# A change to a kernel

A Trainium2 kernel in Tile. Each change is traced through the code before it is run; then its result is given, and at the end why.

## The inputs

From the reference program:

~~~python
D_MODEL = 1024
BATCH = 1
SEQ = 1024
DEPTH = 2
D_MIX = D_MODEL
N_MIXERS = 4
D_GROUP = D_MIX // N_MIXERS
MLA_HEADS = 4
MLA_Q_RANK = D_MODEL // 4
MLA_KV_RANK = D_MODEL // 8
MLA_NOPE = 64
MLA_ROPE = 32
MLA_V = D_GROUP // MLA_HEADS
ROPE_THETA = 10000.0
CONV_WIDTH = 3
CONV_CH = D_GROUP
POOL_WINDOWS = (2, 4, 8, 16)
POOL_GROUPS = len(POOL_WINDOWS)
POOL_CH = D_GROUP // POOL_GROUPS
SWA_HEADS = 4
SWA_KV_HEADS = 2
SWA_HEAD_DIM = D_GROUP // SWA_HEADS
SWA_WINDOW = 128
BLOCK = 128
D_FF = -(-8 * D_MODEL // (3 * 256)) * 256
RMS_EPS = 1e-6
IN_SPLITS = (MLA_Q_RANK, MLA_KV_RANK, MLA_ROPE,
             CONV_CH, CONV_CH, CONV_CH,
             D_GROUP,
             SWA_HEADS * SWA_HEAD_DIM,
             SWA_KV_HEADS * SWA_HEAD_DIM,
             SWA_KV_HEADS * SWA_HEAD_DIM)
D_IN = sum(IN_SPLITS)
kernel_name = "hybrid_parallel_mla_conv_pool_swa"
_drawn_inputs = setup_inputs
def setup_inputs(seed: int = 0) -> dict:
    key = jax.random.key(seed)
    ks = jax.random.split(key, 17)
    f32 = jnp.float32
    def dense(k, shape, fan_in):
        return jax.random.normal(k, shape, f32) * fan_in ** -0.5
    def gain(k, shape):
        return 1.0 + 0.05 * jax.random.normal(k, shape, f32)
    return {
        "x": jax.random.normal(ks[0], (BATCH, SEQ, D_MODEL), f32),
        "attn_norm": gain(ks[1], (DEPTH, D_MODEL)),
        "w_in": dense(ks[2], (DEPTH, D_MODEL, D_IN), D_MODEL),
        "mla_q_norm": gain(ks[3], (DEPTH, MLA_Q_RANK)),
        "w_uq": dense(ks[4], (DEPTH, MLA_Q_RANK, MLA_HEADS * (MLA_NOPE + MLA_ROPE)), MLA_Q_RANK),
        "mla_kv_norm": gain(ks[5], (DEPTH, MLA_KV_RANK)),
        "w_ukv": dense(ks[6], (DEPTH, MLA_KV_RANK, MLA_HEADS * (MLA_NOPE + MLA_V)), MLA_KV_RANK),
        "conv_w": dense(ks[7], (DEPTH, CONV_WIDTH, CONV_CH), CONV_WIDTH),
        "pool_w": dense(ks[8], (DEPTH, POOL_GROUPS, POOL_CH, POOL_CH), POOL_CH),
        "pool_scale": gain(ks[9], (DEPTH, D_GROUP)),
        "swa_sinks": 0.5 * jax.random.normal(ks[10], (DEPTH, SWA_HEADS), f32),
        "mix_norm": gain(ks[11], (DEPTH, D_MIX)),
        "w_o": dense(ks[12], (DEPTH, D_MIX, D_MODEL), D_MIX),
        "ffn_norm": gain(ks[13], (DEPTH, D_MODEL)),
        "w_gate_up": dense(ks[14], (DEPTH, D_MODEL, 2 * D_FF), D_MODEL),
        "w_down": dense(ks[15], (DEPTH, D_FF, D_MODEL), D_FF),
        "final_norm": gain(ks[16], (D_MODEL,)),
    }
def setup_inputs(seed=0):
    import zlib
    import numpy as np
    out = dict(_drawn_inputs(seed))
    spreads = {}
    factors = {'mla_q_norm': 2.682}
    for name, (base, spread) in spreads.items():
        noise = np.random.default_rng([zlib.crc32(name.encode()), seed]).standard_normal(out[name].shape)
        drawn = base * np.exp(spread * noise) if base else spread * noise
        out[name] = __import__('jax').numpy.asarray(drawn.astype(out[name].dtype))
    for name, factor in factors.items():
        out[name] = (out[name] * factor).astype(out[name].dtype)
    return out
~~~

## The kernel

This version passes the check below. Parts that the changes do not touch are left out, as marked.

~~~python
import math
from collections import deque
from contextlib import ExitStack
import numpy as np
import concourse.bass as bass
import concourse.tile as tile
from concourse import mybir
from concourse._compat import with_exitstack
F32 = mybir.dt.float32
F32R = mybir.dt.float32r
AF = mybir.ActivationFunctionType
ALU = mybir.AluOpType
AX = mybir.AxisListType
P = 128
D = 1024
S = 1024
L = 2
HT = 512
NK = D // P
# ... lines 20 to 22 left out
HEADS = 4
NOPE = 64
EPS = 1e-6
# ... lines 26 to 29 left out
PC_ATTN, PC_FFN, PC_MIX, PC_QN, PC_KVN, PC_CONV, PC_PS, PC_SINK = 0, 8, 16, 24, 26, 27, 33, 35
# ... lines 31 to 33 left out
class Slots:
# ... lines 35 to 38 left out
    def half(self):
        if self.halves:
            return self.halves.popleft()
        i = self.pairs.popleft()
        self.halves.append(i + 1)
        return i
    def pair(self):
        return self.pairs.popleft()
    def free(self, i):
        if i ^ 1 in self.halves:
            self.halves.remove(i ^ 1)
            self.pairs.append(i & ~1)
        else:
            self.halves.append(i)
    def free_pair(self, i):
        self.pairs.append(i)
    def ap(self, i):
        return self.t[:, i, :]
    def ap2(self, i):
        return self.t[:, i : i + 2, :].rearrange("p a b -> p (a b)")
@with_exitstack
def trunk_kernel(ctx: ExitStack, tc: tile.TileContext, ins, out):
    nc = tc.nc
    act, dve, pe, pool, sp = nc.scalar, nc.vector, nc.tensor, nc.gpsimd, nc.sync
    cpool = ctx.enter_context(tc.tile_pool(name="const", bufs=1))
    wpool = ctx.enter_context(tc.tile_pool(name="w", bufs=2))
    tpool = ctx.enter_context(tc.tile_pool(name="tmp", bufs=6))
    spool = ctx.enter_context(tc.tile_pool(name="small", bufs=16))
    psum = ctx.enter_context(tc.tile_pool(name="ps", bufs=1, space=bass.MemoryType.PSUM))
    dpool = ctx.enter_context(tc.tile_pool(name="dram", bufs=1, space=bass.MemoryType.DRAM))
    arena_r = cpool.tile([P, N_R, HT], F32R, name="arena_r")
    arena_f = cpool.tile([P, N_F, HT], F32, name="arena_f")
    R, F = Slots(arena_r, N_R), Slots(arena_f, N_F)
    def rd(ap):
        return ap.bitcast(F32)
    cst = cpool.tile([P, CC_N], F32, name="cst")
    sp.dma_start(cst, ins["const"])
    par = cpool.tile([P, L * PC_N + NK], F32, name="par")
    sp.dma_start(par, ins["params"])
    ident = cst[:, CC_ID : CC_ID + P]
    ones_r = cpool.tile([P, P], F32R, name="ones_r")
# ... lines 80 to 87 stand in the diff
        if tag == "wide":
            tag = wide[0]
            wide.rotate(-1)
        return psum.tile([P, HT], F32, name=f"ps_{tag}", tag=tag, bufs=PS_BUFS[tag])
    def tmp():
        return tpool.tile([P, HT], F32, name="t2", tag="t2")
    def small(n):
        return spool.tile([P, n], F32, name=f"sm{n}", tag=f"sm{n}")
    def weights(src, n):
        raw = wpool.tile([P, 2 * HT], F32, name="wraw", tag="wraw")
        sp.dma_start(raw[:, :n], src)
        hi = wpool.tile([P, 2 * HT], F32R, name="whi", tag="whi")
        lo = wpool.tile([P, 2 * HT], F32R, name="wlo", tag="wlo")
# ... lines 101 to 106 stand in the diff
            pe.matmul(o, wh, rh, start=start and k == 0, stop=False)
            pe.matmul(o, wh, rl, start=False, stop=False)
            pe.matmul(o, wl, rh, start=False, stop=stop and k == n - 1)
    def split(hi, lo, f, gain=None):
        if gain is None:
            act.copy(hi, f)
            dve.tensor_tensor(out=lo, in0=f, in1=rd(hi), op=ALU.subtract)
        else:
            act.activation(hi, f, AF.Copy, scale=gain)
            dve.scalar_tensor_tensor(
                out=lo, in0=f, scalar=gain, in1=rd(hi), op0=ALU.mult, op1=ALU.subtract
            )
    def half_split(f, gain=None):
        h, l = R.half(), R.half()
        split(R.ap(h), R.ap(l), f, gain)
        return h, l
    class SumSq:
        def __init__(self):
            self.acc = [None, None]
        def add(self, t, f):
            if self.acc[t] is None:
                self.acc[t] = F.half()
                act.activation(F.ap(self.acc[t]), f, AF.Square)
            else:
                q = tmp()
                act.activation(q, f, AF.Square)
                a = F.ap(self.acc[t])
# ... lines 134 to 153 stand in the diff
        dve.tensor_tensor(out=o, in0=a, in1=b, op=ALU.mult)
    def pcol(l, c, rows=slice(0, P)):
        return par[rows, l * PC_N + c : l * PC_N + c + 1]
    hd = slice(0, 64)
    tl = slice(64, 128)
    def enter(load, gain):
        hh = [[None, None] for _ in range(NK)]
        ss = SumSq()
        xf = {}
        for t in range(2):
            for k in range(NK):
                s = F.half()
                sp.dma_start(F.ap(s), load(k, t))
                hh[k][t] = half_split(F.ap(s), gain(k))
                xf[k] = s
            for k in range(NK):
                ss.add(t, F.ap(xf[k]))
                F.free(xf[k])
        return hh, ss
    x_in = ins["xT"]
    hh, ss = enter(lambda k, t: x_in[k, :, t * HT : (t + 1) * HT], lambda k: pcol(0, PC_ATTN + k))
    dve.tensor_copy(e_r, cst[:, CC_E : CC_E + P])
# ... lines 176 to 184 left out
    for l in range(L):
        def proj_w(m):
            return weights(ins["w_in"][l, m], 2 * HT)
        def proj(w, t, tag="mm"):
            p = ps(tag)
            mm3(
                p,
                [
                    (
                        w[0][:, k * P : (k + 1) * P],
                        w[1][:, k * P : (k + 1) * P],
                        R.ap(hh[k][t][0]),
                        R.ap(hh[k][t][1]),
                    )
                    for k in range(NK)
                ],
            )
            return p
        ratt = [None, None]
        def r_of(t):
            if ratt[t] is None:
                ratt[t] = ss.rnorm(t, D)
            return F.ap(ratt[t])
        y = {}
# ... lines 209 to 215 stand in the diff
                f = tmp()
                dve.scalar_tensor_tensor(
                    out=f, in0=pp[t], scalar=0.125, in1=r_of(t), op0=ALU.mult, op1=ALU.mult
                )
                e, o = R.half(), R.half()
                qs[2 * m][t], qs[2 * m + 1][t] = e, o
                act.copy(R.ap(e)[hd], f[hd])
                act.copy(R.ap(o)[tl], f[tl])
                dve.tensor_tensor(
                    out=R.ap(e)[tl], in0=f[hd], in1=rd(R.ap(e)[hd]), op=ALU.subtract
                )
                dve.tensor_tensor(
                    out=R.ap(o)[hd], in0=f[tl], in1=rd(R.ap(o)[tl]), op=ALU.subtract
                )
        kk = [[R.pair(), R.pair()] for _ in range(2)]
        w = proj_w(2)
        pp = [proj(w, t) for t in range(2)]
        for t in range(2):
            f = tmp()
            mul_to(f, pp[t], r_of(t))
            for g, own, oth in ((0, hd, tl), (1, tl, hd)):
# ... lines 237 to 243 left out
        pp = [proj(w, t) for t in range(2)]
# ... lines 245 to 259 left out
        def swa_unit(g, i):
# ... lines 261 to 276 left out
            nm, rs = small(2), small(2)
            for h in range(2):
                c = CC_SWA + (2 * g + h) * 256
                dve.tensor_tensor_reduce(
# ... lines 281 to 283 left out
                    scale=-1.0,
# ... lines 285 to 287 left out
                    accum_out=nm[:, h : h + 1],
                )
            pr = tmp()
            p3 = pr.rearrange("p (h k) -> p h k", h=2)
            for h in range(2):
                act.activation(
# ... lines 294 to 296 left out
                    bias=nm[:, h : h + 1],
                    scale=-1.0,
                    accum_out=rs[:, h : h + 1],
# ... lines 300 to 340 left out
            if i % 2:
                pyv = py.rearrange("p (i h q) -> p i h q", i=2, h=2)
                tt = tmp()
                for h, rows in ((0, hd), (1, tl)):
                    tv = tt[rows, 0:256].rearrange("p (i q) -> p i q", i=2)
                    o = F.ap(y["d"][g][t])[rows, (b - 1) * P : (b + 1) * P]
                    act.copy(tv, pyv[tl, :, h, :])
                    dve.tensor_tensor(
                        out=o.rearrange("p (i q) -> p i q", i=2),
                        in0=pyv[hd, :, h, :],
                        in1=tv,
                        op=ALU.add,
                    )
        units = deque((g, i) for g in range(2) for i in range(NK))
        def swa_some(n):
            for _ in range(n):
                if units:
                    g, i = units.popleft()
                    swa_unit(g, i)
                    if i == NK - 1:
                        for h in range(2):
                            for t in range(2):
                                R.free(qs[2 * g + h][t])
# ... lines 364 to 377 stand in the diff
                f = tmp()
                mul_to(f, pp[t], r_of(t))
                mul_to(F.ap(z + t), F.ap(z + t), f)
            ac = F.pair()
            zf, af = F.ap2(z), F.ap2(ac)
            c = PC_CONV + ct
            act.activation(af, zf, AF.Copy, scale=pcol(l, c + 4))
            for lag, tap in ((1, c + 2), (2, c)):
                dve.scalar_tensor_tensor(
                    out=af[:, lag:],
                    in0=zf[:, : S - lag],
                    scalar=pcol(l, tap),
                    in1=af[:, lag:],
                    op0=ALU.mult,
# ... lines 392 to 398 stand in the diff
                f = tmp()
# ... lines 400 to 467 stand in the diff
                    out=o[rows, lag:], in0=i[rows, lag:], in1=i[rows, : S - lag], op=ALU.add
                )
            lagged(af, uf, 1)
            if ct == 0:
                lagged(bf, af, 2, tl)
                dve.tensor_copy(bf[hd], af[hd])
                src, dst = bf, af
            else:
                lagged(bf, af, 2)
                lagged(af, bf, 4)
                lagged(bf, af, 8, tl)
                dve.tensor_copy(bf[hd], af[hd])
                src, dst = bf, af
            cf = CC_FIX + 16 * ct
            dve.scalar_tensor_tensor(
                out=dst,
                in0=src,
                scalar=cst[:, CC_INVW + ct : CC_INVW + ct + 1],
                in1=uf,
                op0=ALU.mult,
                op1=ALU.subtract,
            )
            sm = small(16)
            mul_to(sm, src[:, :16], cst[:, cf : cf + 16])
            dve.tensor_tensor(out=dst[:, :16], in0=sm, in1=uf[:, :16], op=ALU.subtract)
            for t in range(2):
                h, lo = half_split(dst[:, t * HT : (t + 1) * HT])
                p = ps("mm")
                cs = slice(ct * P, (ct + 1) * P)
                mm3(p, [(wp[0][:, cs], wp[1][:, cs], R.ap(h), R.ap(lo))])
                act.activation(F.ap(y["c"][ct][t]), p, AF.Copy, scale=pcol(l, PC_PS + ct))
                R.free(h)
# ... lines 500 to 522 stand in the diff
            sp.dma_start(F.ap(s), ins["rope_q"][:, t * HT : (t + 1) * HT])
            r = sq_q.rnorm(t, 2 * P)
# ... lines 525 to 532 stand in the diff
            p = ps("mm")
            for b in range(2):
                j = (jj % 2) * 2 + b
                js = slice(j * P, (j + 1) * P)
                mm3(
                    p[:, b * 256 : (b + 1) * 256],
                    [
# ... lines 540 to 547 stand in the diff
            pv = p.rearrange("p (b h d) -> p b h d", b=2, h=4)
            for hp in range(2):
                o = R.ap(va[jj][hp]).rearrange("p (b h c d) -> p b h c d", b=2, h=2, c=2)
                act.copy(o[:, :, :, 0, :], pv[:, :, 2 * hp : 2 * hp + 2, :])
                dve.tensor_tensor(
                    out=o[:, :, :, 1, :],
                    in0=pv[:, :, 2 * hp : 2 * hp + 2, :],
                    in1=rd(o[:, :, :, 0, :]),
                    op=ALU.subtract,
                )
        def v_of(j, h):
# ... lines 559 to 587 stand in the diff
                    for m in range(2)
                ],
            )
# ... lines 591 to 604 stand in the diff
                for c in range(nch):
                    w_ = HT if c < t else max((b + 1) * P, 256)
                    p = ps("s")
                    pts.append(p)
                    kh = R.ap(kb_[h % 2][0][c])[:, :w_]
                    kl = R.ap(kb_[h % 2][1][c])[:, :w_]
# ... lines 611 to 617 stand in the diff
                        out=n0, in_=pts[0], axis=AX.X, op=ALU.max, negate=True
                    )
                dve.tensor_tensor_reduce(
                    out=pts[t][:, :wd],
                    in0=pts[t][:, :wd],
                    in1=cst[:, CC_TRI + HT - wd : CC_TRI + HT],
                    scale=-1.0,
                    scalar=n0 if nch == 2 else 3.0e38,
                    op0=ALU.add,
                    op1=ALU.min,
                    accum_out=nm,
# ... lines 629 to 638 stand in the diff
                    scale=-1.0,
                    accum_out=rs[:, 0:1],
                )
                if nch == 2:
# ... lines 643 to 658 stand in the diff
                b0 = max(j - 4 * t, 0)
                c0 = b0 * P
                p = ps("t")
# ... lines 662 to 668 stand in the diff
                split(R.ap(th)[:, c0:], R.ap(tlo)[:, c0:], p[:, c0:])
                if b0 == 3:
                    for s in (th, tlo):
                        pool.memset(rd(R.ap(s)[:, 256:384]), 0.0)
                    c0 = 256
                for n, s in enumerate((th, tlo)):
                    pe.matmul(
                        py[:, c0:],
                        v_of(j, h),
                        R.ap(s)[:, c0:],
                        start=j == 0 and n == 0,
                        stop=j == nj - 1 and n == 1,
# ... lines 681 to 731 stand in the diff
                    R.free(kb_[s][n][t])
# ... lines 733 to 788 stand in the diff
                            [
                                (
                                    w[0][:, k * P : (k + 1) * P],
                                    w[1][:, k * P : (k + 1) * P],
                                    R.ap(h2[k][t][0]),
                                    R.ap(h2[k][t][1]),
                                )
                                for k in range(NK)
# ... lines 797 to 809 stand in the diff
                for k in range(NK):
                    for t in range(2):
                        for s in h2[k][t]:
                            R.free(s)
                for t in range(2):
                    F.free(r2[t])
                pl = act.preload_act_table_set("natural_log_exp_and_others")
                if pl is not None:
                    tc.add_manual_dep(
                        pl.ins,
                        last_silu.ins.name,
                        mybir.DependencyInfo(
                            mybir.DependencyClass.NoSync, mybir.DependencyReason.DATA
# ... lines 823 to 859 stand in the diff
        for d in range(NK):
            a = F.ap(x[d][t])
            g = par[:, L * PC_N + d : L * PC_N + d + 1]
            dve.scalar_tensor_tensor(
                out=a, in0=a, scalar=g, in1=F.ap(r), op0=ALU.mult, op1=ALU.mult
            )
            sp.dma_start(out[d, :, t * HT : (t + 1) * HT], a)
def _constants():
    f = np.float32
    inv = f(1) / (f(10000.0) ** (np.arange(0, 32, 2, dtype=f) / f(32)))
    ang = (np.arange(S, dtype=f)[:, None] * inv[None, :]).astype(f).astype(np.float64)
# ... lines 871 to 873 left out
    rope_q = np.concatenate([np.full((64, S), sc, f), cc * sc, ss * sc]).astype(f)
    rope_k = np.concatenate([cc, ss, cc, ss]).astype(f)
# ... lines 876 to 885 left out
    for ct in range(2):
# ... lines 887 to 894 left out
def _layout(i):
# ... lines 896 to 905 left out
    cq, ckv, kr, gb, gc, u, pl, q, k, v = (w[:, :, o[n] : o[n + 1]] for n in range(10))
# ... lines 907 to 916 left out
    kr = np.concatenate([kr, kr[:, :, 16:], kr[:, :, :16]], axis=2)
# ... lines 918 to 923 left out
    a["w_o"] = c(tiles(i["w_o"])).reshape(L, NK, P, D)
# ... lines 925 to 927 left out
    parts, f0 = [], 0
    for nf in CHUNKS:
# ... lines 930 to 934 left out
    for ct in range(2):
# ... lines 936 to 938 left out
    conv = i["conv_w"].reshape(L, 3, 2, P).transpose(3, 0, 1, 2).reshape(P, L, 6)
# ... lines 940 to 957 left out
def kernel(**inputs):
# ... lines 959 to 964 left out
    feeds, ins = {}, {}
    for name, a in arrays.items():
        feeds[f"in_{name}"] = a
        ins[name] = nc.dram_tensor(
# ... lines 969 to 976 left out
~~~

## The check

Each version is built for the chip and then run in the instruction-level simulator with its race detector on. The run must end, and the outputs must be finite and agree with the reference within bounds. A version can fail by a data race, a semaphore race, a deadlock, NaN or inf, wrong values, a read of memory that it has not written, or a refusal by the build. The simulator fills memory that was never written with NaN and refuses most reads of bytes that still belong to an earlier tile. Tile gives a tile its slot at its first write; tiles of one tag take their slots in the order in which the code first writes them, while other ready work may be reordered; a deadlock over slots is found when the kernel is built.

## Change 1, to the kernel above

~~~diff
--- before.py
+++ after.py
@@ -80,8 +80,14 @@
     dve.memset(rd(ones_r), 1.0)
     e_r = cpool.tile([P, P], F32R, name="e_r")
     nsink = cpool.tile([P, L * 4], F32, name="nsink")
+    epst = cpool.tile([P, 3], F32, name="epst")
+    epsc = {}
+    for i, n in enumerate((P, 2 * P, D)):
+        dve.memset(epst[:, i : i + 1], EPS * n / P)
+        epsc[n] = epst[:, i : i + 1]
     act.preload_act_table_set("natural_log_exp_and_others")
     xs = dpool.tile([NK, P, S], F32, name="xs")
+    xp = dpool.tile([NK, P, S], F32, name="xp")
     PS_BUFS = {"mm": 2, "s": 3, "t": 2, "pv": 1}
     wide = deque(["mm", "s", "mm", "s", "t", "s", "t"])
     def ps(tag):
@@ -101,6 +107,14 @@
         act.copy(hi[:, :n], raw[:, :n])
         dve.tensor_tensor(out=lo[:, :n], in0=raw[:, :n], in1=rd(hi[:, :n]), op=ALU.subtract)
         return hi, lo
+    def weights_slots(src, m, n):
+        raw = wpool.tile([P, 2 * HT], F32, name="wraw", tag="wraw")
+        sp.dma_start(raw[:, : m * n].rearrange("p (m n) -> p m n", m=m), src)
+        h, l = R.pair(), R.pair()
+        hi, lo = R.ap2(h)[:, : m * n], R.ap2(l)[:, : m * n]
+        act.copy(hi, raw[:, : m * n])
+        dve.tensor_tensor(out=lo, in0=raw[:, : m * n], in1=rd(hi), op=ALU.subtract)
+        return h, l
     def mm3(o, terms, start=True, stop=True):
         n = len(terms)
         for k, (wh, wl, rh, rl) in enumerate(terms):
@@ -134,20 +148,24 @@
                 dve.tensor_tensor(out=a, in0=a, in1=q, op=ALU.add)
         def rnorm(self, t, n):
             a = F.ap(self.acc[t])
-            h, l = half_split(a)
+            e = epsc[n]
+            h, l = R.half(), R.half()
+            act.activation(R.ap(h), a, AF.Identity, bias=e)
+            dve.scalar_tensor_tensor(
+                out=R.ap(l), in0=a, scalar=e, in1=rd(R.ap(h)), op0=ALU.add, op1=ALU.subtract
+            )
             p = ps("t")
             pe.matmul(p, ones_r, R.ap(h), start=True, stop=False)
             pe.matmul(p, ones_r, R.ap(l), start=False, stop=True)
             R.free(h)
             R.free(l)
-            dve.tensor_scalar(
-                out=a, in0=p, scalar1=1.0 / n, scalar2=EPS, op0=ALU.mult, op1=ALU.add
-            )
             r0, q = tmp(), tmp()
-            act.activation(r0, a, AF.Ln)
+            act.activation(r0, p, AF.Ln, scale=1.0 / n)
             act.activation(r0, r0, AF.Exp, scale=-0.5)
             act.activation(q, r0, AF.Square)
-            dve.scalar_tensor_tensor(out=q, in0=a, scalar=-0.5, in1=q, op0=ALU.mult, op1=ALU.mult)
+            dve.scalar_tensor_tensor(
+                out=q, in0=p, scalar=-0.5 / n, in1=q, op0=ALU.mult, op1=ALU.mult
+            )
             dve.scalar_tensor_tensor(out=a, in0=q, scalar=1.5, in1=r0, op0=ALU.add, op1=ALU.mult)
             return self.acc[t]
     def mul_to(o, a, b):
@@ -209,7 +227,7 @@
         def ytiles(g):
             y[g] = [[F.half() for _ in range(2)] for _ in range(2)]
         qs = [[None, None] for _ in range(4)]
-        for m in range(2):
+        def swa_q(m):
             w = proj_w(m)
             pp = [proj(w, t) for t in range(2)]
             for t in range(2):
@@ -364,14 +382,31 @@
                         for n2 in range(2):
                             R.free_pair(kk[g][n2])
                             R.free(vs[g][n2])
+        def group_scale(g):
+            sg = SumSq()
+            for t in range(2):
+                for c in range(2):
+                    sg.add(t, F.ap(y[g][c][t]))
+                r = sg.rnorm(t, 2 * P)
+                for c in range(2):
+                    a = F.ap(y[g][c][t])
+                    mul_to(a, a, F.ap(r))
+                F.free(r)
+        mixed = {}
+        def group_split(t):
+            for g, order in (("d", 3), ("c", 2), ("b", 1)):
+                for c in range(2):
+                    s = y[g][c][t]
+                    mixed[g, c, t] = half_split(F.ap(s), pcol(l, PC_MIX + 2 * order + c))
+                    F.free(s)
         ytiles("b")
-        for ct in range(2):
+        def conv(ct, n):
             z = F.pair()
             w = proj_w(4 + 3 * ct)
             pp = [proj(w, t) for t in range(2)]
             for t in range(2):
                 mul_to(F.ap(z + t), pp[t], r_of(t))
-            swa_some(3)
+            swa_some(n)
             w = proj_w(5 + 3 * ct)
             pp = [proj(w, t) for t in range(2)]
             for t in range(2):
@@ -392,7 +427,7 @@
                     op1=ALU.add,
                 )
             F.free_pair(z)
-            swa_some(3)
+            swa_some(n)
             w = proj_w(6 + 3 * ct)
             pp = [proj(w, t) for t in range(2)]
             for t in range(2):
@@ -400,68 +435,18 @@
                 mul_to(f, pp[t], r_of(t))
                 mul_to(F.ap(y["b"][ct][t]), F.ap(ac + t), f)
             F.free_pair(ac)
-            swa_some(3)
-        cq = [[None, None], [None, None]]
-        sq_q = SumSq()
-        for m in range(2):
-            w = proj_w(10 + m)
-            pp = [proj(w, t) for t in range(2)]
-            for t in range(2):
-                f = tmp()
-                mul_to(f, pp[t], r_of(t))
-                cq[m][t] = half_split(f, pcol(l, PC_QN + m))
-                sq_q.add(t, f)
-            swa_some(1)
-        ckv = [None, None]
-        sq_kv = SumSq()
-        w = proj_w(12)
-        pp = [proj(w, t) for t in range(2)]
-        for t in range(2):
-            s = F.half()
-            mul_to(F.ap(s), pp[t], r_of(t))
-            sq_kv.add(t, F.ap(s))
-            r = sq_kv.rnorm(t, P)
-            mul_to(F.ap(s), F.ap(s), F.ap(r))
-            F.free(r)
-            ckv[t] = half_split(F.ap(s), pcol(l, PC_KVN))
-            F.free(s)
-        swa_some(1)
-        raw = wpool.tile([P, HT], F32, name="wraw", tag="wraw")
-        sp.dma_start(raw, ins["w_kr"][l])
-        wkr = wpool.tile([P, 2 * HT], F32R, name="whi", tag="whi")
-        rv = raw.rearrange("p (k c) -> p k c", k=NK)
-        wv = wkr.rearrange("p (k h c) -> p k h c", k=NK, h=2)
-        act.copy(wv[:, :, 0, :], rv)
-        dve.tensor_tensor(out=wv[:, :, 1, :], in0=rv, in1=rd(wv[:, :, 0, :]), op=ALU.subtract)
-        krot = []
-        for t in range(2):
-            p = ps("mm")
-            for k in range(NK):
-                for n in range(2):
-                    pe.matmul(
-                        p,
-                        wkr[:, k * P : (k + 1) * P],
-                        R.ap(hh[k][t][n]),
-                        start=k == 0 and n == 0,
-                        stop=k == NK - 1 and n == 1,
-                    )
-            tk = F.half()
-            sp.dma_start(F.ap(tk), ins["rope_k"][:, t * HT : (t + 1) * HT])
-            mul_to(F.ap(tk), F.ap(tk), r_of(t))
-            f = tmp()
-            mul_to(f, p, F.ap(tk))
-            F.free(tk)
-            krot.append(half_split(f))
-        swa_some(1)
+            swa_some(n)
+        swa_q(0)
         ytiles("c")
         wp = weights(ins["pool_w"][l], 2 * P)
         for ct in range(2):
-            w = proj_w(8 + ct) if False else proj_w((13, 14)[ct])
+            w = proj_w(13 + ct)
             pp = [proj(w, t) for t in range(2)]
             u, a, b = F.pair(), F.pair(), F.pair()
             uf, af, bf = F.ap2(u), F.ap2(a), F.ap2(b)
             for t in range(2):
                 mul_to(F.ap(u + t), pp[t], r_of(t))
+            swa_some(4)
             def lagged(o, i, lag, rows=slice(0, P)):
                 dve.tensor_copy(o[rows, :lag], i[rows, :lag])
                 dve.tensor_tensor(
@@ -500,23 +485,65 @@
                 R.free(lo)
             for s in (u, a, b):
                 F.free_pair(s)
+        swa_q(1)
+        conv(0, 3)
         swa_some(len(units))
-        for k in range(NK):
+        cq = [[None, None], [None, None]]
+        sq_q = SumSq()
+        for m in range(2):
+            w = proj_w(10 + m)
+            pp = [proj(w, t) for t in range(2)]
             for t in range(2):
-                for s in hh[k][t]:
-                    R.free(s)
+                f = tmp()
+                mul_to(f, pp[t], r_of(t))
+                cq[m][t] = half_split(f, pcol(l, PC_QN + m))
+                sq_q.add(t, f)
+        ckv = [None, None]
+        sq_kv = SumSq()
+        w = proj_w(12)
+        pp = [proj(w, t) for t in range(2)]
         for t in range(2):
-            F.free(ratt[t])
-        kb_ = [[[R.half() for _ in range(2)] for _ in range(2)] for _ in range(2)]
+            s = F.half()
+            mul_to(F.ap(s), pp[t], r_of(t))
+            sq_kv.add(t, F.ap(s))
+            r = sq_kv.rnorm(t, P)
+            mul_to(F.ap(s), F.ap(s), F.ap(r))
+            F.free(r)
+            ckv[t] = half_split(F.ap(s), pcol(l, PC_KVN))
+            F.free(s)
+        raw = wpool.tile([P, HT], F32, name="wraw", tag="wraw")
+        sp.dma_start(raw, ins["w_kr"][l])
+        wkr = wpool.tile([P, 2 * HT], F32R, name="whi", tag="whi")
+        rv = raw.rearrange("p (k c) -> p k c", k=NK)
+        wv = wkr.rearrange("p (k h c) -> p k h c", k=NK, h=2)
+        act.copy(wv[:, :, 0, :], rv)
+        dve.tensor_tensor(out=wv[:, :, 1, :], in0=rv, in1=rd(wv[:, :, 0, :]), op=ALU.subtract)
+        kb_ = [[[None, None], [None, None]] for _ in range(2)]
         for t in range(2):
             p = ps("mm")
+            for k in range(NK):
+                for n in range(2):
+                    pe.matmul(
+                        p,
+                        wkr[:, k * P : (k + 1) * P],
+                        R.ap(hh[k][t][n]),
+                        start=k == 0 and n == 0,
+                        stop=k == NK - 1 and n == 1,
+                    )
+            tk = F.half()
+            sp.dma_start(F.ap(tk), ins["rope_k"][:, t * HT : (t + 1) * HT])
+            mul_to(F.ap(tk), F.ap(tk), r_of(t))
+            f = tmp()
+            mul_to(f, p, F.ap(tk))
+            F.free(tk)
+            kr = half_split(f)
+            p = ps("t")
             for n in range(2):
-                pe.matmul(p, e_r, R.ap(krot[t][n]), start=n == 0, stop=n == 1)
+                pe.matmul(p, e_r, R.ap(kr[n]), start=n == 0, stop=n == 1)
+                R.free(kr[n])
             for s in range(2):
-                hi, lo = R.ap(kb_[s][0][t])[tl], R.ap(kb_[s][1][t])[tl]
-                split(hi, lo, p[tl])
-            R.free(krot[t][0])
-            R.free(krot[t][1])
+                kb_[s][0][t], kb_[s][1][t] = R.half(), R.half()
+                split(R.ap(kb_[s][0][t])[tl], R.ap(kb_[s][1][t])[tl], p[tl])
         tq = []
         for t in range(2):
             s = F.half()
@@ -525,8 +552,18 @@
             mul_to(F.ap(s), F.ap(s), F.ap(r))
             F.free(r)
             tq.append(s)
-        wq = weights(ins["w_uq"][l], 2 * HT)
-        wkv = weights(ins["w_ukv"][l], HT)
+        group_scale("d")
+        group_scale("c")
+        conv(1, 0)
+        group_scale("b")
+        for k in range(NK):
+            for t in range(2):
+                for s in hh[k][t]:
+                    R.free(s)
+        for t in range(2):
+            F.free(ratt[t])
+        group_split(0)
+        wv = weights(ins["w_ukv"][l, :, 2 * P :], 2 * P)
         va = [[R.half() for _ in range(2)] for _ in range(4)]
         for jj in range(4):
             t = jj // 2
@@ -540,8 +577,8 @@
                         (
                             R.ap(ckv[t][0])[:, js],
                             R.ap(ckv[t][1])[:, js],
-                            wkv[0][:, 256:512],
-                            wkv[1][:, 256:512],
+                            wv[0][:, : 2 * P],
+                            wv[1][:, : 2 * P],
                         )
                     ],
                 )
@@ -559,29 +596,23 @@
             o = R.ap(va[j // 2][h // 2])
             c = (j % 2) * 256 + (h % 2) * P
             return o[:, c : c + P]
-        ytiles("a")
-        pk = {}
-        def keys(h):
-            s = h % 2
+        y["a"] = [[None, None], [None, None]]
+        def keys(hp):
+            w = weights(ins["w_ukv"][l, :, hp * P : (hp + 1) * P], P)
             for t in range(2):
-                if s == 0:
-                    p = pk[t] = ps("mm")
-                    cs = slice((h // 2) * P, (h // 2 + 1) * P)
-                    mm3(p, [(wkv[0][:, cs], wkv[1][:, cs], R.ap(ckv[t][0]), R.ap(ckv[t][1]))])
-                else:
-                    p = pk[t]
-                own = hd if s == 0 else tl
-                hi, lo = R.ap(kb_[s][0][t])[hd], R.ap(kb_[s][1][t])[hd]
-                act.copy(hi, p[own])
-                dve.tensor_tensor(out=lo, in0=p[own], in1=rd(hi), op=ALU.subtract)
+                p = ps("mm")
+                mm3(p, [(w[0][:, :P], w[1][:, :P], R.ap(ckv[t][0]), R.ap(ckv[t][1]))])
+                for s, own in ((0, hd), (1, tl)):
+                    split(R.ap(kb_[s][0][t])[hd], R.ap(kb_[s][1][t])[hd], p[own])
         def queries(h, t):
+            w = weights(ins["w_uq"][l, :, h * 2 * P : (h + 1) * 2 * P], 2 * P)
             p = ps("mm")
             mm3(
                 p,
                 [
                     (
-                        wq[0][:, h * 256 + m * P : h * 256 + (m + 1) * P],
-                        wq[1][:, h * 256 + m * P : h * 256 + (m + 1) * P],
+                        w[0][:, m * P : (m + 1) * P],
+                        w[1][:, m * P : (m + 1) * P],
                         R.ap(cq[m][t][0]),
                         R.ap(cq[m][t][1]),
                     )
@@ -591,14 +622,20 @@
             f = tmp()
             mul_to(f, p, F.ap(tq[t]))
             return half_split(f)
-        def scores(h, t):
-            q = queries(h, t)
+        def scores(h, t, q):
             pr = []
+            own = [F.half(), F.half(), F.half()]
+            diag = ((own[0], 0), (own[1], 0), (own[0], P), (own[2], 0))
             for b in range(4):
                 i = 4 * t + b
                 bs = slice(b * P, (b + 1) * P)
-                chunks = [F.half() for _ in range(t + 1)]
                 nch = t + 1
+                wd = (b + 1) * P
+                s, c = diag[b]
+                chunks = [F.ap(s)[:, c : c + wd]]
+                if t:
+                    own.append(F.half())
+                    chunks.insert(0, F.ap(own[-1]))
                 rs = small(2)
                 nm = small(1)
                 pts = []
@@ -611,7 +648,6 @@
                     pe.matmul(p[:, :w_], R.ap(q[0])[:, bs], kh, start=True, stop=False)
                     pe.matmul(p[:, :w_], R.ap(q[0])[:, bs], kl, start=False, stop=False)
                     pe.matmul(p[:, :w_], R.ap(q[1])[:, bs], kh, start=False, stop=True)
-                wd = (b + 1) * P
                 if nch == 2:
                     n0 = small(1)
                     dve.tensor_reduce(
@@ -629,10 +665,10 @@
                 )
                 if nch == 2:
                     act.activation(
-                        F.ap(chunks[0]), pts[0], AF.Exp, bias=nm, scale=1.0, accum_out=rs[:, 1:2]
+                        chunks[0], pts[0], AF.Exp, bias=nm, scale=1.0, accum_out=rs[:, 1:2]
                     )
                 act.activation(
-                    F.ap(chunks[t])[:, :wd],
+                    chunks[t],
                     pts[t][:, :wd],
                     AF.Exp,
                     bias=nm,
@@ -643,16 +679,15 @@
                     dve.tensor_tensor(out=rs[:, 0:1], in0=rs[:, 0:1], in1=rs[:, 1:2], op=ALU.add)
                 dve.reciprocal(rs[:, 0:1], rs[:, 0:1])
                 for c in range(nch):
-                    n = HT if c < t else wd
-                    a = F.ap(chunks[c])[:, :n]
+                    a = chunks[c]
                     dve.tensor_scalar(
                         out=a, in0=a, scalar1=rs[:, 0:1], scalar2=None, op0=ALU.mult
                     )
                 pr.append(chunks)
             R.free(q[0])
             R.free(q[1])
-            return pr
-        def mix_values(h, t, pr):
+            return pr, own
+        def mix_values(h, t, pr, own):
             py = ps("pv")
             nj = 4 * t + 4
             for j in range(nj):
@@ -662,7 +697,7 @@
                 for b in range(b0, 4):
                     pe.transpose(
                         p[:, b * P : (b + 1) * P],
-                        F.ap(pr[b][j // 4])[:, (j % 4) * P : (j % 4 + 1) * P],
+                        pr[b][j // 4][:, (j % 4) * P : (j % 4 + 1) * P],
                         ident,
                     )
                 th, tlo = R.half(), R.half()
@@ -681,51 +716,65 @@
                     )
                 R.free(th)
                 R.free(tlo)
-            for ch in pr:
-                for s in ch:
-                    F.free(s)
+            for s in own:
+                F.free(s)
+            if y["a"][h // 2][t] is None:
+                y["a"][h // 2][t] = F.half()
             rows = hd if h % 2 == 0 else tl
             tt = tmp()
             act.copy(tt[rows], py[tl])
             dve.tensor_tensor(
                 out=F.ap(y["a"][h // 2][t])[rows], in0=py[hd], in1=tt[rows], op=ALU.add
             )
-        mixed = {}
-        def group_norm(g, order):
-            sg = SumSq()
-            mixed[g] = [[None, None], [None, None]]
+        def out_part(d, t):
+            w = weights(ins["w_o"][l, d, :, 2 * P :], 6 * P)
+            s = F.half()
+            src = x_in[d] if l == 0 else xs[d]
+            sp.dma_start(F.ap(s), src[:, t * HT : (t + 1) * HT])
+            p = ps("mm")
+            terms = []
+            for k in (4, 5, 2, 3, 0, 1):
+                hl = mixed["bcd"[k // 2], k % 2, t]
+                ks = slice(k * P, (k + 1) * P)
+                terms.append((w[0][:, ks], w[1][:, ks], R.ap(hl[0]), R.ap(hl[1])))
+            mm3(p, terms)
+            dve.tensor_tensor(out=F.ap(s), in0=F.ap(s), in1=p, op=ALU.add)
+            sp.dma_start(xp[d][:, t * HT : (t + 1) * HT], F.ap(s))
+            F.free(s)
+        parts = deque((d, t) for t in range(2) for d in range(NK))
+        def out_some(n):
+            for _ in range(n):
+                d, t = parts.popleft()
+                out_part(d, t)
+                if d == NK - 1:
+                    for g in "dcb":
+                        for c in range(2):
+                            for s in mixed.pop((g, c, t)):
+                                R.free(s)
+                    if t == 0:
+                        group_split(1)
+        steps = ((0, 0), (0, 1), (1, 0), (1, 1), (2, 0), (2, 1), (3, 1), (3, 0))
+        prev = None
+        keys(0)
+        qn = queries(*steps[0])
+        for n, (h, t) in enumerate(steps):
+            if n == 4:
+                keys(1)
+            q = qn
+            if n + 1 < len(steps):
+                qn = queries(*steps[n + 1])
+            pr = scores(h, t, q)
+            if prev:
+                mix_values(*prev)
+            prev = (h, t, *pr)
+            out_some(2)
+        mix_values(*prev)
+        for sl in cq + [ckv]:
             for t in range(2):
-                for c in range(2):
-                    sg.add(t, F.ap(y[g][c][t]))
-                r = sg.rnorm(t, 2 * P)
-                for c in range(2):
-                    a = F.ap(y[g][c][t])
-                    mul_to(a, a, F.ap(r))
-                    mixed[g][c][t] = half_split(a, pcol(l, PC_MIX + 2 * order + c))
-                    F.free(y[g][c][t])
-                F.free(r)
-        prev = None
-        group_norm("d", 3)
-        for h in range(HEADS):
-            keys(h)
-            for t in range(2):
-                pr = scores(h, t)
-                if prev:
-                    mix_values(*prev)
-                prev = (h, t, pr)
-            if h == 0:
-                group_norm("b", 1)
-            if h == 3:
-                for m in range(2):
-                    for t in range(2):
-                        for s in cq[m][t]:
-                            R.free(s)
-                for t in range(2):
-                    for s in ckv[t]:
-                        R.free(s)
-                    F.free(tq[t])
-                group_norm("c", 2)
-        mix_values(*prev)
+                for s in sl[t]:
+                    R.free(s)
+        for t in range(2):
+            F.free(tq[t])
         for s in range(2):
             for n in range(2):
                 for t in range(2):
@@ -733,56 +782,80 @@
         for jj in range(4):
             for hp in range(2):
                 R.free(va[jj][hp])
-        group_norm("a", 0)
-        ks = [(g, c) for g in ("d", "b", "c", "a") for c in range(2)]
-        kw = {"a": 0, "b": 1, "c": 2, "d": 3}
+        wa = []
+        for n in range(2):
+            src = ins["w_o"][l, 4 * n : 4 * n + 4, :, : 2 * P].rearrange("d p n -> p d n")
+            wa.append(weights_slots(src, 4, 2 * P))
         x = [[None, None] for _ in range(NK)]
         h2 = [[None, None] for _ in range(NK)]
         ss2 = SumSq()
-        for d in range(NK):
-            w = weights(ins["w_o"][l, d], 2 * HT)
-            for t in range(2):
-                s = x[d][t] = F.half()
-                src = x_in[d] if l == 0 else xs[d]
-                sp.dma_start(F.ap(s), src[:, t * HT : (t + 1) * HT])
+        sg = SumSq()
+        for t in (1, 0):
+            for d in range(NK):
+                x[d][t] = F.half()
+                sp.dma_start(F.ap(x[d][t]), xp[d][:, t * HT : (t + 1) * HT])
+            for c in range(2):
+                sg.add(t, F.ap(y["a"][c][t]))
+            r = sg.rnorm(t, 2 * P)
+            ma = []
+            for c in range(2):
+                a = F.ap(y["a"][c][t])
+                mul_to(a, a, F.ap(r))
+                ma.append(half_split(a, pcol(l, PC_MIX + c)))
+                F.free(y["a"][c][t])
+            F.free(r)
+            for d in range(NK):
                 p = ps("wide")
-                mm3(
-                    p,
-                    [
-                        (
-                            w[0][:, (2 * kw[g] + c) * P : (2 * kw[g] + c + 1) * P],
-                            w[1][:, (2 * kw[g] + c) * P : (2 * kw[g] + c + 1) * P],
-                            R.ap(mixed[g][c][t][0]),
-                            R.ap(mixed[g][c][t][1]),
-                        )
-                        for g, c in ks
-                    ],
-                )
-                a = F.ap(s)
+                wh, wl = (R.ap2(i) for i in wa[d // 4])
+                terms = []
+                for c in range(2):
+                    o = (d % 4) * 2 * P + c * P
+                    ks = slice(o, o + P)
+                    terms.append((wh[:, ks], wl[:, ks], R.ap(ma[c][0]), R.ap(ma[c][1])))
+                mm3(p, terms)
+                a = F.ap(x[d][t])
                 dve.tensor_tensor(out=a, in0=a, in1=p, op=ALU.add)
+                h2[d][t] = half_split(a, pcol(l, PC_FFN + d))
                 ss2.add(t, a)
-                if d == NK - 1 and t == 1:
-                    pass
-        for g, c in ks:
-            for t in range(2):
-                for s in mixed[g][c][t]:
+            for hl in ma:
+                for s in hl:
                     R.free(s)
-        for d in range(NK):
-            for t in range(2):
-                h2[d][t] = half_split(F.ap(x[d][t]), pcol(l, PC_FFN + d))
-        r2 = [ss2.rnorm(t, D) for t in range(2)]
+        for pair in wa:
+            for i in pair:
+                R.free_pair(i)
+        r2 = [None, None]
+        def r2_of(t):
+            if r2[t] is None:
+                r2[t] = ss2.rnorm(t, D)
+            return F.ap(r2[t])
         last = l == L - 1
         ss = SumSq()
         hh = [[None, None] for _ in range(NK)]
         ff0 = 0
+        def down(w, o, acts, d, t):
+            p = ps("wide")
+            mm3(
+                p,
+                [
+                    (
+                        w[0][:, o + n * P : o + (n + 1) * P],
+                        w[1][:, o + n * P : o + (n + 1) * P],
+                        R.ap(hl[t][0]),
+                        R.ap(hl[t][1]),
+                    )
+                    for n, hl in enumerate(acts)
+                ],
+            )
+            a = F.ap(x[d][t])
+            dve.tensor_tensor(out=a, in0=a, in1=p, op=ALU.add)
         for ci, nf in enumerate(CHUNKS):
             acts = []
             for f_ in range(ff0, ff0 + nf):
                 sil = [None, None]
-                both = []
+                both = [None, None]
                 for gu in range(2):
                     w = weights(ins["w_gu"][l, f_, gu], 2 * HT)
-                    for t in range(2):
+                    for t in (1, 0):
                         p = ps("wide")
                         mm3(
                             p,
@@ -797,13 +870,13 @@
                             ],
                         )
                         f = tmp()
-                        mul_to(f, p, F.ap(r2[t]))
+                        mul_to(f, p, r2_of(t))
                         if gu == 0:
                             last_silu = act.activation(f, f, AF.Silu)
                             sil[t] = f
                         else:
                             dve.tensor_tensor(out=f, in0=f, in1=sil[t], op=ALU.mult)
-                            both.append(half_split(f))
+                            both[t] = half_split(f)
                 acts.append(both)
             final_chunk = ci == len(CHUNKS) - 1
             if final_chunk:
@@ -823,37 +896,42 @@
                         ),
                         reason="table set",
                     )
-            for d in range(NK):
+            ws = []
+            for d in range(0, NK, 2 if final_chunk else 1):
                 o = ff0 * D * P + d * nf * P * P
-                src = ins["w_dn"][l, o : o + nf * P * P].rearrange("(p n) -> p n", p=P)
-                w = weights(src, nf * P)
+                m = 2 if final_chunk else 1
+                src = ins["w_dn"][l, o : o + m * nf * P * P]
+                src = src.rearrange("(m p n) -> p m n", m=m, p=P)
+                if final_chunk:
+                    i, j = weights_slots(src, m, nf * P)
+                    ws.append((i, j))
+                    continue
+                w = weights(src[:, 0, :], nf * P)
                 for t in range(2):
-                    p = ps("wide")
-                    mm3(
-                        p,
-                        [
-                            (
-                                w[0][:, n * P : (n + 1) * P],
-                                w[1][:, n * P : (n + 1) * P],
-                                R.ap(acts[n][t][0]),
-                                R.ap(acts[n][t][1]),
-                            )
-                            for n in range(nf)
-                        ],
-                    )
-                    a = F.ap(x[d][t])
-                    dve.tensor_tensor(out=a, in0=a, in1=p, op=ALU.add)
-                    if final_chunk:
+                    down(w, 0, acts, d, t)
+            if final_chunk:
+                for t in range(2):
+                    for d in range(NK):
+                        i, j = ws[d // 2]
+                        down((R.ap2(i), R.ap2(j)), (d % 2) * nf * P, acts, d, t)
+                        a = F.ap(x[d][t])
                         if not last:
                             hh[d][t] = half_split(a, pcol(l + 1, PC_ATTN + d))
                             sp.dma_start(xs[d][:, t * HT : (t + 1) * HT], a)
                         ss.add(t, a)
                         if not last:
                             F.free(x[d][t])
-            for both in acts:
-                for hl in both:
-                    for s in hl:
-                        R.free(s)
+                        if t == 1 and d % 2:
+                            R.free_pair(i)
+                            R.free_pair(j)
+                    for both in acts:
+                        for s in both[t]:
+                            R.free(s)
+            else:
+                for both in acts:
+                    for hl in both:
+                        for s in hl:
+                            R.free(s)
             ff0 += nf
     for t in range(2):
         r = ss.rnorm(t, D)
~~~

### Trace

1. Hunks in order.
- `epst`/`epsc`: [P,3] SBUF eps columns; DRAM tile `xp`.
- `weights_slots`: tag `wraw`, two R pairs.
- `rnorm`: eps moved before the matmul; `Ln` and DVE read PSUM `p` (tag `t`).
- `swa_q(m)`, `conv(ct, n)`, `group_scale`, `group_split`: blocks become functions, reordered.
- `kb_` rope rows built per `t`; `wv`; `weights` per head pair in `keys(hp)` and per head in `queries`.
- `scores`: packed F slots `own`/`diag`; `mix_values`: lazy `y["a"]`.
- `out_part`, `out_some`, `steps`: partial output projection through `xp`; new order of keys, queries, scores.
- Tail: `wa`, `t` in (1,0), lazy `r2_of`, `down`, final chunk through `ws`.

2. `rnorm`. Is eps right? Each of 128 partitions gets `EPS*n/P`; `ones_r` sums them to `EPS*n`; `scale=1.0/n` gives mean+EPS. Callers use n = P, 2P, D, all three keys of `epsc`. The Newton step uses `-0.5/n * p`, the same quantity. The bias is a [P,1] SBUF pointer, written by the memsets before any use. The DVE op has one PSUM input. ACT and DVE both read one bank, but the DVE op needs `q`, which descends from the `Ln`. Identity: the Trainium skill page "ScalarE: Activation LUTs" lists it as filler in every set. Closed.

3. SWA order. `swa_q(0)` fills `qs[0]`, `qs[1]`. The pool loop runs `swa_some(4)` twice: units (0,0..7), needing `qs[0..1]` only. `swa_q(1)` then fills `qs[2]`, `qs[3]`; `conv(0,3)` offers 9 calls for the 8 units of g=1. `conv(1,0)` runs before `hh` and `ratt` are freed. The body of `swa_unit` is partly left out. The variable `w` from `proj_w(13+ct)` is consumed by `pp` before `swa_some`.

4. Tags `whi`/`wlo`, bufs=2. `wp` takes one slot and is read at the end of ct=0 and ct=1. `proj_w(13)` takes the other; `proj_w(14)` needs a slot, and 13's readers are the ct=0 projections, so it is released independent of `wp`. `wkr`, `wv`, keys, queries and `out_part` weights are each read at once. `weights_slots` uses only `wraw`, released after its split. No slot cycle.

5. Group c scaling and split. `group_split` orders d=3, c=2, b=1, as the old `group_norm` did; a gets `PC_MIX + c`, order 0. `group_scale` covers both `t` before `group_split(0)`. `group_split(1)` runs after part (7,0), the 8th part, at n=3; parts (d,1) start at n=4. 8 steps × 2 = 16 parts, so `popleft` never empties.

6. `out_part` indices. `w_o[l,d,:,256:]` holds k-blocks 2..7, which are b0,b1,c0,c1,d0,d1. Local k=0,1 maps to "b", 2,3 to "c", 4,5 to "d", with `ks = k*P`. Match. `wa[n]` holds 4 × 256 = 1024 columns; offset `(d%4)*256 + c*128` is block c of group a. `xp[d]` half `t` is stored in `out_part` and loaded in the tail; it is a DRAM pool tile, so Tile orders the load after the store. All 16 halves are written first.

7. Keys. `w_ukv` columns 0..255 are keys (old `cs = (h//2)*P`), 256..511 values. `keys(hp)` writes `[hd]` rows of `kb_[0]` (head 2hp) and `kb_[1]` (head 2hp+1). Which keys does each step see?
- n=0..3: h = 0,0,1,1, keys(0).
- n=4: `keys(1)` is traced before `scores(2,0)`, and after `scores(1,1)` at n=3, the last reader of the old keys. `mix_values` reads no `kb_`.
- n=4..7: h = 2,2,3,3, keys(1).
The arena access history orders the overwrite. In `split`, `in0` is PSUM `p[tl]` and `in1` SBUF `[hd]`, as in the removed lines, and only one input is SBUF, so the quadrant rule of the Trainium skill page "VectorE: DVE Perf Modes" is not touched. The `[tl]` rope rows are written before `keys(0)` and stay.

8. Queries ahead. `qn` for step n+1 is split into R halves at once, its `mm` tile is released by `mul_to`. n=7 uses the `qn` made at n=6 for (3,0). `cq`, `tq`, `ckv` are freed after the loop; `cq + [ckv]` gives three lists indexed by `t`, each a pair.

9. Packing in `scores`. b=0: own0[0:128]; b=1: own1[0:256]; b=2: own0[128:512], wd=384; b=3: own2[0:512]. Disjoint and in bounds. With t=1, `chunks[0]` is a full new slot and `chunks[1]` the diagonal. `mix_values` reads `pr[b][j//4]` block `j%4` for b ≥ b0; for diagonal j, `j%4 = b0 ≤ b`, inside wd. All read columns are written by the `Exp`. `y["a"][h//2][t]`: even h writes `hd`, odd h `tl`; both heads run for each t.

10. PSUM tags during the loop. `mm` (2): keys holds one at a time, as do queries and `out_part`. `pv` (1): each `py` is drained at the end of its `mix_values`. `s` (3): at most 2 per b. In the FFN, `r2_of` takes `ps("t")` while a wide `p` is live. If that `p` is tag `t`, it holds one slot; the previous `t` tile is already drained by its add, so the second slot is free. Tag `t2` (6): at the first `mul_to`, `f` is requested before `r0`, `q` but written after them; live are `f`, `r0`, `q` and at most one `sil`: 4 of 6.

11. Arena use. `R.pair()` raises if no whole pair is left. Final chunk: `h2` (32 halves) is freed before `ws` takes 8 pairs; then `acts` 4·nf halves, `hh` grows to 16 at t=0, `acts` t=0 are freed, and pairs return during t=1. `weights_slots` needs `2*nf*128 ≤ 1024`, so nf ≤ 4 in the last chunk. `CHUNKS`, `N_R` and `N_F` are left out, so neither this nor the totals can be formed. Attention peak for R: cq 8, ckv 4, kb 8, va 8, mixed 12, q 4, th 2 = 46 halves, against the earlier phase with `hh` 32 plus cq 8, ckv 4, kb 8 = 52. In the tail, `wa` takes 4 pairs when nearly all of R is free, since `hh` is gone.

12. Down offsets. `o = ff0*D*P + d*nf*P*P` for d = 0,2,4,6 spans two d blocks laid out (m p n); the tile layout is p,(m n), and `down` reads offset `(d%2)*nf*P`. `ws[d//2]` is freed at t=1 after odd d, its last use. `hh[d][t]`, `xs` and `ss` are produced after the last add to `x[d][t]`. `both[t]` is indexed, so the (1,0) order is harmless. `xs[d]` of layer 0 is read in layer 1's `out_part` after its store.

13. Weighing. No printed line gives a fault. The riskiest new access is the overwrite of `kb_[s][..][hd]` by `keys(1)`, closed by `if n == 4: keys(1)` standing after `scores(1,1)` and before `scores(2,0)`; next is the `xp` round trip, closed by its being a `dpool.tile`. The remaining risk is arena exhaustion or the last chunk's width, which rest on constants left out. The forecast is that it passes.

Verdict before the run: it passes the check (chance of passing: 70 in 100).

### Result

The version passed the check.

## Why change 1 passed

A near version deadlocked:

~~~text
DeadlockException: Deadlock detected!
Tile whi_2135 (needed by I-2137, InstTensorCopy from kernel.py::107) is waiting for a slot of tag 'whi' (without tag= or offset=, a tile's tag is its name) of pool 'w' (bufs=2); all of that tag's slots are held by whi_2001, whi_2007.
Tile wraw_2312 (needed by I-2313, InstDMACopy from kernel.py::104) is waiting for a slot of tag 'wraw' (without tag= or offset=, a tile's tag is its name) of pool 'w' (bufs=2); all of that tag's slots are held by wraw_2133, wraw_2161.
Tile ps_t_2438 (needed by I-2439, InstMatmult from kernel.py::698) is waiting for a slot of tag 't' of pool 'ps' (bufs=2); all of that tag's slots are held by ps_t_2420, ps_t_2429.
[cut]
~~~

From that version to this one:

~~~diff
--- before.py
+++ after.py
@@ -564,6 +564,5 @@
             F.free(ratt[t])
         group_split(0)
-        wq = weights(ins["w_uq"][l], 2 * HT)
-        wkv = weights(ins["w_ukv"][l], HT)
+        wv = weights(ins["w_ukv"][l, :, 2 * P :], 2 * P)
         va = [[R.half() for _ in range(2)] for _ in range(4)]
         for jj in range(4):
@@ -579,6 +578,6 @@
                             R.ap(ckv[t][0])[:, js],
                             R.ap(ckv[t][1])[:, js],
-                            wkv[0][:, 256:512],
-                            wkv[1][:, 256:512],
+                            wv[0][:, : 2 * P],
+                            wv[1][:, : 2 * P],
                         )
                     ],
@@ -600,11 +599,12 @@
         y["a"] = [[None, None], [None, None]]
         def keys(hp):
-            cs = slice(hp * P, (hp + 1) * P)
+            w = weights(ins["w_ukv"][l, :, hp * P : (hp + 1) * P], P)
             for t in range(2):
                 p = ps("mm")
-                mm3(p, [(wkv[0][:, cs], wkv[1][:, cs], R.ap(ckv[t][0]), R.ap(ckv[t][1]))])
+                mm3(p, [(w[0][:, :P], w[1][:, :P], R.ap(ckv[t][0]), R.ap(ckv[t][1]))])
                 for s, own in ((0, hd), (1, tl)):
                     split(R.ap(kb_[s][0][t])[hd], R.ap(kb_[s][1][t])[hd], p[own])
         def queries(h, t):
+            w = weights(ins["w_uq"][l, :, h * 2 * P : (h + 1) * 2 * P], 2 * P)
             p = ps("mm")
             mm3(
@@ -612,6 +612,6 @@
                 [
                     (
-                        wq[0][:, h * 256 + m * P : h * 256 + (m + 1) * P],
-                        wq[1][:, h * 256 + m * P : h * 256 + (m + 1) * P],
+                        w[0][:, m * P : (m + 1) * P],
+                        w[1][:, m * P : (m + 1) * P],
                         R.ap(cq[m][t][0]),
                         R.ap(cq[m][t][1]),
~~~

The place most exposed was the weight pool `w`, created with `bufs=2`: tags `whi` and `wlo` have two slots each. The change puts `out_some(2)` inside the attention loop, and every `out_part` calls `weights(...)`, asking for a new `whi` tile there.

In the near version `wq` and `wkv` were loaded once before the loop. `wkv` is read again by `keys(1)` at `n == 4`, and `wq` by `queries(*steps[n + 1])` up to n=6. Both slots stay held while the first `out_part`, at n=0, needs a third. The message shows this: `whi_2135` waits for tag 'whi', held by `whi_2001, whi_2007`, which are `wq` and `wkv`, the two `weights` calls standing back to back before the loop. The later readers write `ps("mm")` tiles, and tiles of one tag are first written in code order, so they stand behind the `mm` tile of the stuck `out_part`, whose matmuls need the waiting weights; the message is cut before the cycle closes. The `wraw` wait likely follows, as `wraw_2133` cannot be split; `ps_t_2438` is likely a further consequence. The build found it, so no program existed.

The rule comes from the code and the message: a tile keeps its slot at least until its last reader, so two long-lived tiles fill a two-slot tag. This version keeps these weight tiles short-lived: `wv` is read only by the `va` loop, and `keys` and `queries` each open with their own `w = weights(...)` slice, read within that call.

The trace in hindsight. Step 4 decided it: `wv`, keys, queries and `out_part` weights are each consumed at once, so `whi`/`wlo` never hold two long-lived tiles.

Step 10 is false in "live are `f`, `r0`, `q` and at most one `sil`: 4 of 6". `r2_of` runs `rnorm` only at gu=0 of the first `f_`; at t=0 `r0`, `q` and `sil[1]` are live, and `f` takes its slot when written, after `q` is read: at most 3 hold data at once.

Steps 3, 7 (the `w_ukv` key columns, taken from the old slices), 11 and 12 rested on left-out lines. Step 11 is false in its attention peak of 46 halves: `scores` frees `q` before `mix_values` takes `th` and `tlo`, so q 4 and th 2 are never held together and the peak is 44. The pass settles step 11's doubts: both arenas suffice and the last chunk has nf ≤ 4. The chip: not run.

To carry over. When a change interleaves a new call that allocates from a pool tag into an existing loop, count the tiles of that tag still read later in the loop plus the new one against `bufs`. If the long-lived ones fill the slots, look for a slot cycle, which the build reports as a deadlock.
